# A change to a kernel

A Trainium2 kernel in Tile. Each change is traced through the code before it is run; then its result is given, and at the end why.

## The inputs

From the reference program:

~~~python
D_MODEL = 1024
BATCH = 1
SEQ = 4096
DEPTH = 1
MIX_WIDTH = D_MODEL
CONV_WIDTH = MIX_WIDTH // 2
ATTN_HEADS = 8
HEAD_DIM = (MIX_WIDTH - CONV_WIDTH) // ATTN_HEADS
ATTN_WIDTH = ATTN_HEADS * HEAD_DIM
CONV_K = 3
DILATED_CONFIGS = ((128, 1), (512, 4), (2048, 16))
Q_BLOCK = 128
NUM_BUCKETS = 32
MAX_DISTANCE = 1024
EPS = 1e-6
NEG = -1e30
kernel_name = "hybrid_shortconv_dilated_attn_block"
_drawn_inputs = setup_inputs
def setup_inputs(seed: int = 0) -> dict:
    key = jax.random.key(seed)
    ks = jax.random.split(key, 9)
    proj_cols = 4 * CONV_WIDTH + 4 * ATTN_WIDTH
    x = jax.random.normal(ks[0], (BATCH, SEQ, D_MODEL), jnp.float32)
    norm_w = 1.0 + 0.05 * jax.random.normal(ks[1], (D_MODEL,), jnp.float32)
    w_in = jax.random.normal(ks[2], (D_MODEL, proj_cols), jnp.float32) * D_MODEL ** -0.5
    conv_w = jax.random.normal(ks[3], (CONV_K, CONV_WIDTH), jnp.float32) * CONV_K ** -0.5
    conv_b = 0.01 * jax.random.normal(ks[4], (CONV_WIDTH,), jnp.float32)
    q_norm_w = 1.0 + 0.05 * jax.random.normal(ks[5], (HEAD_DIM,), jnp.float32)
    k_norm_w = 1.0 + 0.05 * jax.random.normal(ks[6], (HEAD_DIM,), jnp.float32)
    rel_bias = 0.5 * jax.random.normal(ks[7], (NUM_BUCKETS, ATTN_HEADS), jnp.float32)
    w_out = jax.random.normal(ks[8], (MIX_WIDTH, D_MODEL), jnp.float32) * MIX_WIDTH ** -0.5
    return {"x": x, "norm_w": norm_w, "w_in": w_in, "conv_w": conv_w, "conv_b": conv_b,
            "q_norm_w": q_norm_w, "k_norm_w": k_norm_w, "rel_bias": rel_bias, "w_out": w_out}
def setup_inputs(seed=0):
    import zlib
    import numpy as np
    out = dict(_drawn_inputs(seed))
    spreads = {}
    factors = {'conv_b': 8.0, 'q_norm_w': 8.0, 'k_norm_w': 8.0, 'rel_bias': 3.227}
    for name, (base, spread) in spreads.items():
        noise = np.random.default_rng([zlib.crc32(name.encode()), seed]).standard_normal(out[name].shape)
        drawn = base * np.exp(spread * noise) if base else spread * noise
        out[name] = __import__('jax').numpy.asarray(drawn.astype(out[name].dtype))
    for name, factor in factors.items():
        out[name] = (out[name] * factor).astype(out[name].dtype)
    return out
~~~

## The kernel

This version passes the check below. Parts that the changes do not touch are left out, as marked.

~~~python
import math
from contextlib import ExitStack
import concourse.bass as bass
import concourse.tile as tile
from concourse import mybir
from concourse._compat import with_exitstack
import concourse._compat as _compat
def _warn_once_fixed(msg, *args, **kwargs):
    kwargs.pop("level", None)
_compat.warn_once_per_call_stack = _warn_once_fixed
_compat.log.warn_once_per_call_stack = _warn_once_fixed
F32 = mybir.dt.float32
F32R = mybir.dt.float32r
F16 = mybir.dt.float16
I32 = mybir.dt.int32
AF = mybir.ActivationFunctionType
OP = mybir.AluOpType
AX = mybir.AxisListType
PSUM = bass.MemoryType.PSUM
DRAM = bass.MemoryType.DRAM
S = 4096
D = 1024
WC = 4 * D
H = 8
DH = 64
KT = D // 128
NT = S // 128
DILS = (1, 4, 16)
HALF = 64
NBK = 32
EPS = 1e-6
RW = 2 * (DH + 2)
P_SCALE = 16384.0
V_SCALE = 1024.0
QK_SCALE = 1024.0
BIG = 3.0e38
VEC = 383
def dap(t, off, dims):
    return bass.AP(tensor=t.tensor, offset=t.offset + off, ap=[list(d) for d in dims])
@with_exitstack
def tile_hybrid_block(
    ctx: ExitStack,
    tc: tile.TileContext,
    x: bass.AP,
    norm_w: bass.AP,
    w_in: bass.AP,
    conv_w: bass.AP,
    conv_b: bass.AP,
    q_norm_w: bass.AP,
    k_norm_w: bass.AP,
    rel_bias: bass.AP,
    w_out: bass.AP,
    onehot: bass.AP,
    out: bass.AP,
):
    nc = tc.nc
    ctx.enter_context(tc.manual_schedule())
    xf = x.rearrange("b s d -> (b s) d")
    of = out.rearrange("b s d -> (b s) d")
    dram = ctx.enter_context(tc.tile_pool(name="dram", bufs=1, space=DRAM))
    hT_d = [dram.tile([128, KT, 256], F32, name=f"hT{c}") for c in range(16)]
    qs_d = dram.tile([H, 128, S], F16, name="qs_d")
    ks_d = dram.tile([H, 128, S], F16, name="ks_d")
    v_d = dram.tile([S, H, 128], F16, name="v_d")
# ... lines 65 to 74 stand in the diff
    cvec = consts.tile([128, DH], F32, name="cvec")
    cw = consts.tile([128, 4, 4], F32, name="cw")
    wh = [wpool.tile([128, 512], F32R, name=f"wh{i}") for i in range(16)]
    wl = [wpool.tile([128, 512], F32R, name=f"wl{i}") for i in range(16)]
    hbh = [wpool.tile([128, KT, 256], F32R, name=f"hbh{i}") for i in range(2)]
    hbl = [wpool.tile([128, KT, 256], F32R, name=f"hbl{i}") for i in range(2)]
    def split(hi, lo, src, hi_eng, lo_eng):
        if hi_eng is nc.scalar:
            nc.scalar.activation(hi, src, AF.Copy)
        else:
# ... lines 85 to 91 stand in the diff
        got = {}
        def dma(n):
            got[n] = stage_in(pieces[n][2])
# ... lines 95 to 114 stand in the diff
        for i in range(8 * g, 8 * g + 8):
            kt, j = i // 2, i % 2
            src = w_out[kt * 128:(kt + 1) * 128, j * 512:(j + 1) * 512]
# ... lines 118 to 123 stand in the diff
    wl2 = [pa.tile([128, 512], F32R, name=f"wl2_{i}") for i in range(16)]
    vinv = pa.tile([128, 512], F32, name="vinv")
    mhalf = pa.tile([128, H], F32, name="mhalf")
    nc.vector.memset(mhalf, -0.5)
    XT = {}
    def load_x(t):
        XT[t] = pa.tile([128, D], F32, name="xt", bufs=2)
        nc.sync.dma_start(XT[t], xf[t * 128:(t + 1) * 128, :])
    load_x(0)
    nwc = pa.tile([128, KT], F32, name="nwc")
    nc.sync.dma_start(nwc, dap(norm_w, 0, [[1, 128], [128, KT]]))
# ... lines 135 to 141 stand in the diff
    ones = pa.tile([128, 128], F32R, name="ones")
    nc.vector.tensor_scalar(ones, jp, 0.0, 1.0, op0=OP.mult, op1=OP.add)
    def w_in_piece(cg, kt):
# ... lines 145 to 170 stand in the diff
        for g in range(2):
            p = ps.tile([128, 4, 128], F32, name=f"pxt{g}")
# ... lines 173 to 179 stand in the diff
            nc.gpsimd.tensor_tensor(lo[:, s], h32, hi[:, s].bitcast(F32), op=OP.subtract)
            nc.sync.dma_start(hT_d[t // 2][:, s, half], h32)
        HT[t] = (hi, lo)
    def mm(ts, j, hi_w, lo_w):
        out = [ps.tile([128, 512], F32, name=f"pd{(j + n) % 4}") for n in range(len(ts))]
        for kt in range(KT):
            for p, t in zip(out, ts):
                hi, lo = HT[t]
                nc.tensor.matmul(p, hi[:, kt, :], hi_w[kt], start=kt == 0, stop=False)
                nc.tensor.matmul(p, hi[:, kt, :], lo_w[kt], start=False, stop=False)
# ... lines 190 to 207 stand in the diff
    def stacks(t, which):
        p = ps.tile([128, H, 128], F16, name="pst", bufs=2)
        q16 = Q16.pop((t, which))
        for h in range(H):
            nc.tensor.transpose(p[:, h, :], q16[:, h, :], ident16)
        e = pa.tile([128, H, 128], F16, name="ste", bufs=2)
        nc.scalar.activation(e, p, AF.Copy)
        dst = qs_d if which == "q" else ks_d
        nc.sync.dma_start(dap(dst, t * 128, [[S, 128], [128 * S, H], [1, 128]]), e)
    def post_v(t, p):
        v16 = pa.tile([128, H, 128], F16, name="h16v")
        pv = p.rearrange("p (h d) -> p h d", h=H)
        nc.scalar.activation(v16[:, :, 0:DH], pv, AF.Copy)
        nc.vector.tensor_tensor(v16[:, :, DH:128], pv, v16[:, :, 0:DH], op=OP.subtract)
        nc.sync.dma_start(v_d[t * 128:(t + 1) * 128], v16)
    def post_z(t, p):
        th = pa.tile([128, 512], F32, name="wk", bufs=3)
        nc.scalar.activation(th, p, AF.Tanh, scale=0.5)
        sz = pa.tile([128, 512], F32, name="sz")
# ... lines 227 to 336 stand in the diff
        nc.sync.dma_start(cw[:, :, j], dap(conv_w, j * 512, [[1, 128], [128, 4]]))
    nc.sync.dma_start(cw[:, :, 3], dap(conv_b, 0, [[1, 128], [128, 4]]))
    nc.vector.tensor_scalar(cw, cw, 0.5, None, op0=OP.mult)
    HP = {}
    def load_h(n, g):
        if n < 32:
            h32 = pb.tile([128, 2, 256], F32, name="hb32", bufs=2)
            nc.sync.dma_start(h32, hT_d[n % 16][:, 2 * g:2 * g + 2])
            HP[n, g] = h32
    def split_h(n, g):
        if n < 32:
            s = slice(2 * g, 2 * g + 2)
            split(hbh[n % 2][:, s], hbl[n % 2][:, s], HP.pop((n, g)), nc.vector, nc.gpsimd)
    MB, GB = {}, {}
    bg = []
    todo = []
    def conv_tail(c, cg, m, gt):
        w = 257 if c == 15 else 256
        cc = pb.tile([128, 257], F32, name="cc")
        cy = pb.tile([128, 257], F32, name="cy", bufs=2)
        k = cw[:, cg, :]
        a = 1 if c == 0 else 0
        t0 = c * 256 - 1
        def f0():
            nc.vector.tensor_scalar(cc[:, :w], m[:, 0:w], k[:, 0:1], k[:, 3:4], op0=OP.mult, op1=OP.add)
        def f1():
            nc.vector.scalar_tensor_tensor(cc[:, :w], m[:, 1:1 + w], k[:, 1:2], cc[:, :w], op0=OP.mult, op1=OP.add)
        def f2():
            nc.vector.scalar_tensor_tensor(cc[:, :w], m[:, 2:2 + w], k[:, 2:3], cc[:, :w], op0=OP.mult, op1=OP.add)
            nc.gpsimd.tensor_tensor(cy[:, :w], cc[:, :w], gt[:, :w], op=OP.mult)
# ... lines 367 to 375 stand in the diff
            for g in range(2):
                cg = 2 * sweep + g
                m = pb.tile([128, 259], F32, name=f"mb{g}", bufs=2)
                gt = pb.tile([128, 257], F32, name=f"gb{g}", bufs=2)
                if c == 0:
                    nc.vector.memset(m[:, 0:2], 0.0)
                    nc.vector.memset(gt[:, 0:1], 0.0)
                else:
                    nc.vector.tensor_copy(m[:, 0:2], MB[g][:, 256:258])
                    nc.vector.tensor_copy(gt[:, 0:1], GB[g][:, 256:257])
                if c == 15:
                    nc.vector.memset(m[:, 258:259], 0.0)
                MB[g], GB[g] = m, gt
                cu = cs = None
                for e, j in enumerate((0, 2, 3, 1)):
                    p = ps.tile([128, 256], F32, name="pc", bufs=3)
                    for kt in range(KT):
                        wj = slice(j * 128, j * 128 + 128)
                        w_h, w_l = wh[g * 8 + kt][:, wj], wl[g * 8 + kt][:, wj]
                        nc.tensor.matmul(p, w_h, hi[:, kt, :], start=kt == 0, stop=False)
                        nc.tensor.matmul(p, w_h, lo[:, kt, :], start=False, stop=False)
                        nc.tensor.matmul(p, w_l, hi[:, kt, :], start=False, stop=kt == KT - 1)
                        if kt < KT - 1:
                            yield
                    if j == 0:
                        cu = pb.tile([128, 256], F32, name="cu")
                        nc.scalar.activation(cu, p, AF.Copy)
                    elif j == 2:
                        nc.vector.tensor_tensor(m[:, 2:258], p, cu, op=OP.mult)
                    elif j == 3:
                        ct = pb.tile([128, 256], F32, name="ct")
                        nc.scalar.activation(ct, p, AF.Tanh, scale=0.5)
                        cs = pb.tile([128, 256], F32, name="cs")
                        nc.vector.scalar_tensor_tensor(cs, ct, 1.0, p, op0=OP.add, op1=OP.mult)
                    else:
                        nc.vector.tensor_tensor(gt[:, 1:257], p, cs, op=OP.mult)
                        todo.extend(conv_tail(c, cg, m, gt))
                    if g == 0:
                        split_h(n + 1, e)
                        load_h(n + 1 + (e + 2) // 4, (e + 2) % 4)
                    yield
                if c == 15:
                    bg.extend(conv_w_tasks(1, g) if sweep == 0 else w_out_tasks(g))
    dense = conv_gen()
    state = dict(done=False, owed=0.0)
    def fill(n):
        state["owed"] += n
        while state["owed"] >= 1.0 and not state["done"]:
            state["owed"] -= 1.0
            if bg:
                bg.pop(0)()
            if todo:
                todo.pop(0)()
            try:
                next(dense)
            except StopIteration:
                state["done"] = True
    qs = [pb.tile([128, S], F16, name=f"qs{i}") for i in range(2)]
    ks = [pb.tile([128, S], F16, name=f"ks{i}") for i in range(2)]
    kx = [pb.tile([128, S], F16, name=f"kx{i}") for i in range(2)]
    bt = pb.tile([128, 3, 2, 256], F32, name="bt")
    def load_bias(pr, g):
        for i in range(2):
            nc.sync.dma_start(bt[:, g, i, :], dap(bv_d, ((2 * pr + i) * 3 + g) * 128 * VEC + 127, [[VEC - 1, 128], [1, 256]]))
    def load_stacks(pr, a, b):
        c = slice(a, b)
        for i in range(2):
            h = 2 * pr + i
            nc.sync.dma_start(qs[i][:, c], qs_d[h, :, c])
            nc.sync.dma_start(ks[i][:, c], ks_d[h, :, c])
            nc.sync.dma_start(kx[i][0:64, c], ks_d[h, 64:128, c])
            nc.sync.dma_start(kx[i][64:128, c], ks_d[h, 0:64, c])
    VR = H * 128
    def v_rows(pr, tok, dims):
        return dap(v_d, tok * VR + pr * 256, dims)
    def load_v(pr, g, grp):
        d = DILS[g]
        vt = pb.tile([128, 12, 256], F16, name="vt", bufs=2)
        if d == 16:
            r = grp * 4
            nc.sync.dma_start(vt[0:64, 0:4, :], v_rows(pr, r, [[16 * VR, 64], [VR, 4], [1, 256]]))
            nc.sync.dma_start(vt[:, 4:8, :], v_rows(pr, 16 * 64 + r, [[16 * VR, 128], [VR, 4], [1, 256]]))
            nc.sync.dma_start(vt[0:64, 8:12, :], v_rows(pr, 16 * 192 + r, [[16 * VR, 64], [VR, 4], [1, 256]]))
        elif d == 4:
            r = grp
            nc.sync.dma_start(vt[0:64, 0, :], v_rows(pr, r, [[4 * VR, 64], [1, 256]]))
            nc.sync.dma_start(vt[:, 1:8, :], v_rows(pr, 4 * 64 + r, [[4 * VR, 128], [512 * VR, 7], [1, 256]]))
            nc.sync.dma_start(vt[0:64, 8, :], v_rows(pr, 4 * 960 + r, [[4 * VR, 64], [1, 256]]))
        else:
            lo = 1 if grp == 0 else 0
            hi = 8 if grp == 3 else 9
            nc.sync.dma_start(vt[:, lo:hi, :], v_rows(pr, 128 * (8 * grp + lo) - 64, [[VR, 128], [128 * VR, hi - lo], [1, 256]]))
            if grp == 0:
                nc.sync.dma_start(vt[0:64, 0, :], v_rows(pr, 0, [[VR, 64], [1, 256]]))
            if grp == 3:
                nc.sync.dma_start(vt[0:64, 8, :], v_rows(pr, S - 64, [[VR, 64], [1, 256]]))
        return vt
    groups = [(pr, g, grp) for pr in range(4) for g in (0, 2, 1) for grp in range(4)]
    units = []
    for gi, (pr, g, grp) in enumerate(groups):
        d = DILS[g]
        for b in range(8):
            if d == 16:
                r, n, nb = grp * 4 + b // 2, b % 2, 2
                vidx = (b // 2 + 4 * n, b // 2 + 4 * n + 4)
            elif d == 4:
                r, n, nb, vidx = grp, b, 8, (b, b + 1)
            else:
                r, n, nb, vidx = 0, 8 * grp + b, 32, (b, b + 1)
            first, last = n == 0, n == nb - 1
            units.append(dict(pr=pr, g=g, d=d, grp=grp, gi=gi, b=b, r=r, q0=128 * n,
                              k0=128 * n - (0 if first else 64), kn=256 - 64 * first - 64 * last,
                              b0=64 if first else 0, vidx=vidx,
                              parts=[(0, 64 if first else 128), (64 if first else 128, 64 if last else 128)]))
    VT, OT, ST = {}, {}, {}
    def cols(d, r, a, n):
        return slice(r + d * a, r + d * (a + n - 1) + 1, d)
    def qk(u):
        U = units[u]
        if U["b"] == 0:
            OT[U["gi"]] = pb.tile([128, 8, 2, DH + 2], F32, name="ot", bufs=2)
        ot = OT[U["gi"]]
        p = ps.tile([128, 2, 256], F32, name="pS", bufs=2)
        L = pb.tile([128, 2, 256], F32, name="L", bufs=3)
        kn, b = U["kn"], U["b"]
        qc, kc = cols(U["d"], U["r"], U["q0"], 128), cols(U["d"], U["r"], U["k0"], kn)
        for i in range(2):
            nc.tensor.matmul(p[:, i, 0:kn], qs[i][:, qc], ks[i][:, kc], start=True, stop=False)
            nc.tensor.matmul(p[:, i, 0:kn], qs[i][:, qc], kx[i][:, kc], start=False, stop=True)
        for i in range(2):
            nc.vector.tensor_tensor_reduce(
                out=L[:, i, 0:kn], in0=p[:, i, 0:kn], in1=bt[:, U["g"], i, U["b0"]:U["b0"] + kn],
                scale=alpha, scalar=BIG, op0=OP.add, op1=OP.min, accum_out=ot[:, b, i, DH:DH + 1])
        for i in range(2):
            nc.scalar.activation(L[:, i, 0:kn], L[:, i, 0:kn], AF.Exp, scale=-1.0,
                                 bias=ot[:, b, i, DH:DH + 1], accum_out=ot[:, b, i, DH + 1:DH + 2])
        ST[u] = L
    def tr(u):
        U = units[u]
        L = ST[u]
        p = ps.tile([128, 2, 2, 128], F32, name="pT", bufs=2)
        hi = pb.tile([128, 2, 2, 128], F16, name="ph", bufs=2)
        lo = pb.tile([128, 2, 2, 128], F16, name="pl", bufs=2)
        for j, (c0, rows) in enumerate(U["parts"]):
            for i in range(2):
                nc.tensor.transpose(p[0:rows, j, i, :], L[:, i, c0:c0 + rows], identf)
        rr = [r for _, r in U["parts"]]
        pieces = [(128, slice(0, 2))] if rr == [128, 128] else [(rr[0], slice(0, 1)), (rr[1], slice(1, 2))]
        for rows, j in pieces:
            nc.scalar.activation(hi[0:rows, j], p[0:rows, j], AF.Copy, scale=P_SCALE)
        for rows, j in pieces:
            nc.vector.scalar_tensor_tensor(lo[0:rows, j], p[0:rows, j], P_SCALE, hi[0:rows, j],
                                           op0=OP.mult, op1=OP.subtract)
        ST[u] = (hi, lo)
    def av(u):
        U = units[u]
        hi, lo = ST.pop(u)
        vt = VT[U["gi"]]
        p = ps.tile([128, 2, DH], F32, name="pO")
        for i in range(2):
            seq = []
            for j, (_, rows) in enumerate(U["parts"]):
                v = vt[0:rows, U["vidx"][j], i * 128:i * 128 + 128]
                seq += [(hi[0:rows, j, i, :], v[:, 0:DH]), (hi[0:rows, j, i, :], v[:, DH:128]),
                        (lo[0:rows, j, i, :], v[:, 0:DH])]
            for n, (a, v) in enumerate(seq):
                nc.tensor.matmul(p[:, i, :], a, v, start=n == 0, stop=n == len(seq) - 1)
        ot = OT[U["gi"]]
        nc.scalar.activation(ot[:, U["b"], :, 0:DH], p, AF.Copy)
        if U["b"] == 7:
            g, grp, d = U["g"], U["grp"], U["d"]
            base, R = U["pr"] * RW, 4 * RW
            src = ot.rearrange("p b i e -> p b (i e)")
            if d == 16:
                for n in range(2):
                    dst = dap(o_d[g], (2048 * n + 4 * grp) * R + base, [[16 * R, 128], [R, 4], [1, RW]])
                    nc.sync.dma_start(dst, src[:, n:8:2, :])
            elif d == 4:
                nc.sync.dma_start(dap(o_d[g], grp * R + base, [[4 * R, 128], [512 * R, 8], [1, RW]]), src)
            else:
                nc.sync.dma_start(dap(o_d[g], 1024 * grp * R + base, [[R, 128], [128 * R, 8], [1, RW]]), src)
# ... lines 557 to 566 stand in the diff
    fill(start)
    qk(0)
    qk(1)
    for u in range(NU):
        U = units[u]
        if U["b"] == 0 and U["gi"] + 1 < len(groups):
            VT[U["gi"] + 1] = load_v(*groups[U["gi"] + 1])
        if u + 2 < NU:
            qk(u + 2)
        fill(per / 3)
        tr(u)
        fill(per / 3)
        if u > 0:
            av(u - 1)
        fill(per / 3)
        if state["done"]:
            for _ in range(4):
# ... lines 584 to 589 stand in the diff
                load_stacks(pr + 1, a, a + 1024)
                if U["b"] == 5:
                    load_stacks(pr + 1, 3072, S)
                    load_bias(pr + 1, 1)
            if U["grp"] == 0 and U["b"] == 0:
                load_bias(pr + 1, 0)
                load_bias(pr + 1, 2)
    av(NU - 1)
    while not state["done"]:
        fill(1)
    run_tasks(todo)
    run_tasks(bg)
    phB.close()
    pc = ctx.enter_context(tc.tile_pool(name="pc", bufs=1))
    ps = ctx.enter_context(tc.tile_pool(name="psC", bufs=1, space=PSUM))
    CL, Y, PR = {}, {}, {}
    def c_load(t):
        ot = pc.tile([128, 3, H, DH + 2], F32, name="co", bufs=4)
        r = slice(t * 128, (t + 1) * 128)
        yc = pc.tile([128, 4, 128], F32, name="cyc", bufs=4)
        nc.sync.dma_start(yc, dap(y_d, t * 128, [[S, 128], [128 * S, 4], [1, 128]]))
        for g in range(3):
            nc.sync.dma_start(ot[:, g].rearrange("p h e -> p (h e)"), o_d[g][r].rearrange("p a e -> p (a e)"))
        sz = pc.tile([128, 512], F32, name="csz", bufs=4)
        nc.sync.dma_start(sz, sz_d[r])
        xr = pc.tile([128, D], F32, name="cxr", bufs=4)
        nc.sync.dma_start(xr, xf[r])
        CL[t] = (ot, sz, yc, xr)
    def conv_part(t):
        yc = CL[t][2]
        hi = pc.tile([128, KT, 128], F32R, name="yh", bufs=3)
        lo = pc.tile([128, KT, 128], F32R, name="yl", bufs=3)
        split(hi[:, 0:4], lo[:, 0:4], yc, nc.scalar, nc.gpsimd)
        Y[t] = [hi, lo, None]
    def join(t):
        ot, sz, _, _ = CL[t]
        nm, dn = ot[:, :, :, DH], ot[:, :, :, DH + 1]
        mn = pc.tile([128, H], F32, name="jm", bufs=2)
        nc.vector.tensor_tensor(mn, nm[:, 0], nm[:, 1], op=OP.min)
        nc.vector.tensor_tensor(mn, mn, nm[:, 2], op=OP.min)
        w = pc.tile([128, 3, H], F32, name="jw", bufs=2)
        nc.vector.tensor_tensor(w, mn[:, None, :].to_broadcast([128, 3, H]), nm, op=OP.subtract)
        nc.scalar.activation(w, w, AF.Exp)
        dd = pc.tile([128, 3, H], F32, name="jd", bufs=2)
        nc.vector.tensor_tensor(dd, w, dn, op=OP.mult)
        den = pc.tile([128, H], F32, name="js", bufs=2)
        nc.vector.tensor_tensor(den, dd[:, 0], dd[:, 1], op=OP.add)
        nc.vector.tensor_tensor(den, den, dd[:, 2], op=OP.add)
        nc.vector.reciprocal(mn, den)
        nc.vector.tensor_tensor(w, w, mn[:, None, :].to_broadcast([128, 3, H]), op=OP.mult)
        a = []
        for g in range(3):
            ag = pc.tile([128, H, DH], F32, name=f"ja{g}", bufs=2)
            eng = nc.gpsimd if g == 2 else nc.vector
            eng.tensor_tensor(ag, ot[:, g, :, 0:DH], w[:, g, :, None].to_broadcast([128, H, DH]), op=OP.mult)
            a.append(ag)
        nc.vector.tensor_tensor(a[0], a[0], a[1], op=OP.add)
        nc.vector.tensor_tensor(a[0], a[0], a[2], op=OP.add)
        nc.vector.tensor_tensor(a[0], a[0], sz.rearrange("p (h e) -> p h e", h=H), op=OP.mult)
        Y[t][2] = a[0].rearrange("p h e -> p (h e)")
    def y_transpose(t):
        hi, lo, ya = Y[t]
        p = ps.tile([128, 4, 128], F32, name="py", bufs=2)
        for j in range(4):
            nc.tensor.transpose(p[:, j, :], ya[:, j * 128:(j + 1) * 128], identf)
        split(hi[:, 4:8], lo[:, 4:8], p, nc.scalar, nc.vector)
    def project(t, half):
        hi, lo, _ = Y[t]
        for j in range(2):
            if half == 0:
                PR[t, j] = ps.tile([128, 512], F32, name="pr", bufs=6)
            p = PR[t, j]
            for kt in range(4 * half, 4 * half + 4):
                w_h, w_l = wh[2 * kt + j], wl[2 * kt + j]
                nc.tensor.matmul(p, hi[:, kt, :], w_h, start=kt == 0, stop=False)
                nc.tensor.matmul(p, hi[:, kt, :], w_l, start=False, stop=False)
                nc.tensor.matmul(p, lo[:, kt, :], w_h, start=False, stop=kt == KT - 1)
        if half == 1:
            xr = CL.pop(t)[3]
            res = pc.tile([128, D], F32, name="res", bufs=2)
            for j in range(2):
                c = slice(j * 512, (j + 1) * 512)
                nc.vector.tensor_tensor(res[:, c], PR.pop((t, j)), xr[:, c], op=OP.add)
            nc.sync.dma_start(of[t * 128:(t + 1) * 128, :], res)
            Y.pop(t)
# ... lines 675 to 683 left out
    for t in range(NT):
        if t + 3 < NT:
            c_load(t + 3)
        if t + 2 < NT:
            conv_part(t + 2)
        if t >= 1 and t + 1 < NT:
            project(t + 1, 0)
        project(t, 1)
        if t + 1 < NT:
            y_transpose(t + 1)
        if t + 2 < NT:
            join(t + 2)
def _onehot():
    import numpy as np
    a = np.zeros((NBK + 1, 3, VEC), np.float32)
    hb, me = NBK // 2, NBK // 4
    for g, d in enumerate(DILS):
        for u in range(VEC):
            j = u - 191
            if abs(j) > HALF:
                a[NBK, g, u] = 1e30
# ... lines 705 to 709 left out
_INS = ['x', 'norm_w', 'w_in', 'conv_w', 'conv_b', 'q_norm_w', 'k_norm_w', 'rel_bias', 'w_out']
_OUTS = [((1, 4096, 1024), 'float32')]
def kernel(**inputs):
# ... lines 713 to 719 left out
    named = [(n, _np.ascontiguousarray(inputs[n])) for n in _INS] + [("onehot", _onehot())]
    for name, a in named:
        arrays[f"in_{name}_dram"] = a
        args.append(nc.dram_tensor(f"in_{name}_dram", a.shape, _mybir.dt.from_np(a.dtype), kind="ExternalInput").ap())
    for i, (shape, dtype) in enumerate(_OUTS):
        dt = _mybir.dt.from_np(_np.dtype(dtype))
        args.append(nc.dram_tensor(f"out_{i}_dram", shape, dt, kind="ExternalOutput").ap())
# ... lines 727 to 729 left out
    got = tuple(r.results[0][f"out_{i}_dram"] for i in range(len(_OUTS)))
    return got[0]
~~~

## The check

Each version is built for the chip and then run in the instruction-level simulator with its race detector on. The run must end, and the outputs must be finite and agree with the reference within bounds. A version can fail by a data race, a semaphore race, a deadlock, NaN or inf, wrong values, a read of memory that it has not written, or a refusal by the build. The simulator fills memory that was never written with NaN and refuses most reads of bytes that still belong to an earlier tile. Tile gives a tile its slot at its first write; tiles of one tag take their slots in the order in which the code first writes them, while other ready work may be reordered; a deadlock over slots is found when the kernel is built.

## Change 1, to the kernel above

~~~diff
--- before.py
+++ after.py
@@ -65,10 +65,11 @@
     sz_d = dram.tile([S, 512], F32, name="sz_d")
     y_d = dram.tile([4, 128, S], F32, name="y_d")
     o_d = [dram.tile([S, 4, RW], F32, name=f"o_d{g}") for g in range(3)]
+    vec_d = dram.tile([H, 3, VEC], F32, name="vec_d")
     bv_d = dram.tile([H, 3, 128, VEC], F32, name="bv_d")
     consts = ctx.enter_context(tc.tile_pool(name="consts", bufs=1))
     wpool = ctx.enter_context(tc.tile_pool(name="wpool", bufs=1))
-    stage = ctx.enter_context(tc.tile_pool(name="stage", bufs=3))
+    stage = [None]
     identf = consts.tile([128, 128], F32, name="identf")
     ident16 = consts.tile([128, 128], F16, name="ident16")
     alpha = consts.tile([128, 1], F32, name="alpha")
@@ -85,7 +86,7 @@
             hi_eng.tensor_copy(hi, src)
         lo_eng.tensor_tensor(lo, src, hi.bitcast(F32), op=OP.subtract)
     def stage_in(src):
-        st = stage.tile([128, 512], F32, name="wst")
+        st = stage[0].tile([128, 512], F32, name="wst")
         nc.sync.dma_start(st if len(src.ap) == 2 else st.rearrange("p (a b) -> p a b", a=src.ap[1][1]), src)
         return st
     def w_tasks(pieces):
@@ -95,20 +96,20 @@
         def spl(n):
             hi, lo, _, he, le = pieces[n]
             split(hi, lo, got.pop(n), he, le)
-        tasks = [lambda: dma(0), lambda: dma(1)]
+        tasks = [lambda n=n: dma(n) for n in range(3)]
         for n in range(len(pieces)):
             tasks.append(lambda n=n: spl(n))
-            if n + 2 < len(pieces):
-                tasks.append(lambda n=n: dma(n + 2))
+            if n + 3 < len(pieces):
+                tasks.append(lambda n=n: dma(n + 3))
         return tasks
-    def run_tasks(tasks):
-        for f in tasks:
-            f()
+    def run_tasks(tasks, n=None):
+        for _ in range(len(tasks) if n is None else min(n, len(tasks))):
+            tasks.pop(0)()
     def conv_w_tasks(sweep, g):
         pieces = []
         for kt in range(KT):
             src = dap(w_in, kt * 128 * WC + (2 * sweep + g) * 128, [[WC, 128], [512, 4], [1, 128]])
-            pieces.append((wh[g * 8 + kt], wl[g * 8 + kt], src, nc.scalar, nc.gpsimd))
+            pieces.append((wh[g * 8 + kt], wl[g * 8 + kt], src, nc.scalar, nc.gpsimd if kt % 2 else nc.vector))
         return w_tasks(pieces)
     def w_out_tasks(g):
         pieces = []
@@ -118,6 +119,7 @@
             pieces.append((wh[i], wl[i], src, nc.scalar, nc.gpsimd if i % 2 else nc.vector))
         return w_tasks(pieces)
     phA = ExitStack()
+    stage[0] = phA.enter_context(tc.tile_pool(name="stageA", bufs=4))
     pa = phA.enter_context(tc.tile_pool(name="pa", bufs=1))
     ps = phA.enter_context(tc.tile_pool(name="psA", bufs=1, space=PSUM))
     wh2 = [pa.tile([128, 512], F32R, name=f"wh2_{i}") for i in range(16)]
@@ -135,7 +137,7 @@
     cq = pa.tile([128, 3, DH], F32, name="cq")
     nc.sync.dma_start(cq[:, 0, :], dap(q_norm_w, 0, [[0, 128], [1, DH]]))
     nc.sync.dma_start(cq[:, 1, :], dap(k_norm_w, 0, [[0, 128], [1, DH]]))
-    jp = pa.tile([128, 128], I32, name="jp")
+    jp = pa.tile([128, 128], I32, name="wk", bufs=3)
     nc.gpsimd.iota(jp, pattern=[[1, 128]], base=0, channel_multiplier=-1)
     nc.vector.tensor_scalar(identf, jp, 0.0, None, op0=OP.is_equal)
     nc.vector.tensor_copy(ident16, identf)
@@ -145,26 +147,29 @@
         return w_in[kt * 128:(kt + 1) * 128, cg * 512:(cg + 1) * 512]
     def w_in_tasks(cg, hi, lo):
         return w_tasks([(hi[kt], lo[kt], w_in_piece(cg, kt), nc.scalar, nc.vector) for kt in range(KT)])
-    def rsqrt(ss, n, scale, mul, tag):
-        ms = pa.tile([128, n], F32, name="rs_m" + tag, bufs=2)
-        r0 = pa.tile([128, n], F32, name="rs_r" + tag, bufs=2)
-        tt = pa.tile([128, n], F32, name="rs_t" + tag, bufs=2)
+    def rsqrt1(ss, n, scale, tag):
+        ms = pa.tile([128, n], F32, name="rs_m" + tag, bufs=4)
+        r0 = pa.tile([128, n], F32, name="rs_r" + tag, bufs=4)
         nc.vector.tensor_scalar(ms, ss, scale, EPS, op0=OP.mult, op1=OP.add)
         nc.gpsimd.tensor_tensor(r0, ms, mhalf[:, :n], op=OP.pow)
+        return ms, r0
+    def rsqrt2(rs, mul):
+        ms, r0 = rs
+        tt = pa.tile(ms.shape, F32, name=f"rs_t{ms.shape[1]}", bufs=2)
         nc.vector.tensor_tensor(tt, r0, r0, op=OP.mult)
         nc.vector.tensor_tensor(tt, tt, ms, op=OP.mult)
         nc.vector.tensor_scalar(tt, tt, -0.5 * mul, 1.5 * mul, op0=OP.mult, op1=OP.add)
         nc.vector.tensor_tensor(r0, r0, tt, op=OP.mult)
         return r0
-    XN, HT = {}, {}
-    def stats(t):
-        xn = XT[t]
+    HT = {}
+    RX = {}
+    def stats1(t):
         sq = pa.tile([128, D], F16, name="xsq")
         ss = pa.tile([128, 1], F32, name="ssx", bufs=2)
-        nc.scalar.activation(sq, xn, AF.Square, accum_out=ss)
-        r = rsqrt(ss, 1, 1.0 / D, 1.0, "x")
-        nc.vector.tensor_scalar(xn, xn, r, None, op0=OP.mult)
-        XN[t] = xn
+        nc.scalar.activation(sq, XT[t], AF.Square, accum_out=ss)
+        RX[t] = rsqrt1(ss, 1, 1.0 / D, "x")
+    def stats2(t):
+        nc.vector.tensor_scalar(XT[t], XT[t], rsqrt2(RX.pop(t), 1.0), None, op0=OP.mult)
     def x_transpose(t):
         half = slice((t % 2) * 128, (t % 2) * 128 + 128)
         hi, lo = hbh[(t // 2) % 2][:, :, half], hbl[(t // 2) % 2][:, :, half]
@@ -173,7 +178,7 @@
             h32 = pa.tile([128, 4, 128], F32, name="h32", bufs=3)
             for k in range(4):
                 kt = 4 * g + k
-                nc.tensor.transpose(p[:, k, :], XN[t][:, kt * 128:(kt + 1) * 128], identf)
+                nc.tensor.transpose(p[:, k, :], XT[t][:, kt * 128:(kt + 1) * 128], identf)
             s = slice(4 * g, 4 * g + 4)
             nc.vector.tensor_tensor(h32, p, nwc[:, s, None].to_broadcast([128, 4, 128]), op=OP.mult)
             nc.scalar.activation(hi[:, s], h32, AF.Copy)
@@ -190,18 +195,22 @@
                 nc.tensor.matmul(p, lo[:, kt, :], hi_w[kt], start=False, stop=kt == KT - 1)
         return out
     Q16 = {}
-    def post_qk(t, which, p):
+    PQ = {}
+    def post_qk1(t, which, p):
         sq = pa.tile([128, 512], F32, name="wk", bufs=3)
         nc.scalar.activation(sq, p, AF.Square)
         ss = pa.tile([128, H], F32, name="ssq", bufs=2)
         nc.vector.tensor_reduce(ss, sq.rearrange("p (h d) -> p h d", h=H), axis=AX.X, op=OP.add)
-        r = rsqrt(ss, H, 1.0 / DH, 1.0 if which == "q" else QK_SCALE, "q")
+        PQ[t, which] = (p, rsqrt1(ss, H, 1.0 / DH, "q"))
+    def post_qk2(t, which):
+        p, rs = PQ.pop((t, which))
+        r = rsqrt2(rs, 1.0 if which == "q" else QK_SCALE)
         qn = pa.tile([128, H, DH], F32, name="wk", bufs=3)
         nc.vector.tensor_tensor(qn, p.rearrange("p (h d) -> p h d", h=H),
                                 r[:, :, None].to_broadcast([128, H, DH]), op=OP.mult)
         if which == "q":
             nc.vector.tensor_tensor(qn, qn, cvec[:, None, :].to_broadcast([128, H, DH]), op=OP.mult)
-        q16 = pa.tile([128, H, 128], F16, name="h16" + which, bufs=2 if which == "q" else 1)
+        q16 = pa.tile([128, H, 128], F16, name="h16" + which)
         nc.scalar.activation(q16[:, :, 0:DH], qn, AF.Copy)
         nc.vector.tensor_tensor(q16[:, :, DH:128], qn, q16[:, :, 0:DH], op=OP.subtract)
         Q16[t, which] = q16
@@ -227,110 +236,204 @@
         nc.vector.scalar_tensor_tensor(sz, th, 1.0, p, op0=OP.add, op1=OP.mult)
         nc.gpsimd.tensor_tensor(sz, sz, vinv, op=OP.mult)
         nc.sync.dma_start(sz_d[t * 128:(t + 1) * 128], sz)
-    def v_scale():
-        pcs = ps.tile([128, 512], F32, name="pxt0")
-        for kt in range(KT):
-            st = stage_in(w_in_piece(6, kt))
-            nc.scalar.activation(wh2[kt], st, AF.Abs, scale=nwc[:, kt:kt + 1])
-            nc.tensor.matmul(pcs, ones, wh2[kt], start=kt == 0, stop=kt == KT - 1)
-        vs = pa.tile([128, 512], F32, name="sz")
-        nc.vector.tensor_scalar(vinv, pcs, 1e-30, None, op0=OP.max)
-        nc.vector.reciprocal(vs, vinv)
-        nc.vector.tensor_scalar(vs, vs, V_SCALE, None, op0=OP.mult)
-        nc.vector.tensor_scalar(vinv, vinv, 0.5 / (V_SCALE * P_SCALE), None, op0=OP.mult)
-        return vs
-    def load_wv(vs):
-        for kt in range(KT):
-            st = stage_in(w_in_piece(6, kt))
-            nc.vector.tensor_tensor(st, st, vs, op=OP.mult)
-            split(wh2[kt], wl2[kt], st, nc.scalar, nc.vector)
-    def bias_rows():
-        rb = pa.tile([NBK + 1, H], F32, name="rb")
-        nc.vector.memset(rb, 1.0)
-        nc.sync.dma_start(rb[0:NBK, :], rel_bias)
-        ria = pa.tile([128, 1], F32, name="ria")
-        nc.vector.reciprocal(ria, alpha)
-        for g in range(3):
-            oh = pa.tile([128, 512], F32, name="wk", bufs=3)
-            bv = pa.tile([128, 512], F32, name="sz")
-            nc.sync.dma_start(oh[0:NBK + 1, 0:VEC], onehot[:, g, :])
-            p = ps.tile([128, 512], F32, name="pxt0")
-            nc.tensor.matmul(p[0:H, 0:VEC], rb, oh[0:NBK + 1, 0:VEC], start=True, stop=True)
-            nc.vector.tensor_scalar(bv[0:H, 0:VEC], p[0:H, 0:VEC], ria[0:H, :], BIG, op0=OP.mult, op1=OP.min)
-            nc.sync.dma_start(dap(bv_d, g * 128 * VEC, [[3 * 128 * VEC, H], [VEC, 128], [1, VEC]]),
-                              bv[0:H, None, 0:VEC].to_broadcast([H, 128, VEC]))
+    VS = {}
+    def v_scale_tasks():
+        pcs = ps.tile([128, 512], F32, name="pst", bufs=2)
+        got = {}
+        def dma(n):
+            got[n] = stage_in(w_in_piece(6, n))
+        def add(n):
+            nc.scalar.activation(wh2[n], got.pop(n), AF.Abs, scale=nwc[:, n:n + 1])
+        def fin():
+            for n in range(KT):
+                nc.tensor.matmul(pcs, ones, wh2[n], start=n == 0, stop=n == KT - 1)
+            vs = pa.tile([128, 512], F32, name="sz")
+            nc.vector.tensor_scalar(vinv, pcs, 1e-30, None, op0=OP.max)
+            nc.vector.reciprocal(vs, vinv)
+            nc.vector.tensor_scalar(vs, vs, V_SCALE, None, op0=OP.mult)
+            nc.vector.tensor_scalar(vinv, vinv, 0.5 / (V_SCALE * P_SCALE), None, op0=OP.mult)
+            VS[0] = vs
+        tasks = [lambda n=n: dma(n) for n in range(3)]
+        for n in range(KT):
+            tasks.append(lambda n=n: add(n))
+            if n + 3 < KT:
+                tasks.append(lambda n=n: dma(n + 3))
+        return tasks + [fin]
+    def w_v_tasks():
+        got = {}
+        def dma(n):
+            got[n] = stage_in(w_in_piece(6, n))
+        def spl(n):
+            st = got.pop(n)
+            nc.vector.tensor_tensor(st, st, VS[0], op=OP.mult)
+            split(wh2[n], wl2[n], st, nc.scalar, nc.vector)
+        tasks = [lambda n=n: dma(n) for n in range(3)]
+        for n in range(KT):
+            tasks.append(lambda n=n: spl(n))
+            if n + 3 < KT:
+                tasks.append(lambda n=n: dma(n + 3))
+        return tasks
+    rb = pa.tile([NBK + 1, H], F32, name="rb")
+    ria = pa.tile([128, 1], F32, name="ria")
+    def bias_rows(g):
+        if g == 0:
+            nc.vector.memset(rb, 1.0)
+            nc.sync.dma_start(rb[0:NBK, :], rel_bias)
+            nc.vector.reciprocal(ria, alpha)
+        oh = pa.tile([128, 512], F32, name="wk", bufs=3)
+        bv = pa.tile([128, 512], F32, name="sz")
+        nc.sync.dma_start(oh[0:NBK + 1, 0:VEC], onehot[:, g, :])
+        p = ps.tile([128, 512], F32, name="pxt0")
+        nc.tensor.matmul(p[0:H, 0:VEC], rb, oh[0:NBK + 1, 0:VEC], start=True, stop=True)
+        nc.vector.tensor_scalar(bv[0:H, 0:VEC], p[0:H, 0:VEC], ria[0:H, :], BIG, op0=OP.mult, op1=OP.min)
+        nc.sync.dma_start(vec_d[:, g, :], bv[0:H, 0:VEC])
+    def bias_copies(g):
+        nc.sync.dma_start(dap(bv_d, g * 128 * VEC, [[3 * 128 * VEC, H], [VEC, 128], [1, VEC]]),
+                          dap(vec_d, g * VEC, [[3 * VEC, H], [0, 128], [1, VEC]]))
     def first_chunk():
         for g in range(4):
             st = stage_in(hT_d[0][:, 2 * g:2 * g + 2])
             s = slice(2 * g, 2 * g + 2)
             split(hbh[0][:, s], hbl[0][:, s], st.rearrange("p (k a) -> p k a", k=2), nc.scalar, nc.vector)
-    stats(0)
+    def gains():
+        nc.vector.scalar_tensor_tensor(cq[:, 2, :], cq[:, 0, :], -0.125, cq[:, 1, :], op0=OP.mult, op1=OP.mult)
+        cab = pa.tile([128, DH], F32, name="cab")
+        nc.vector.scalar_tensor_tensor(cab, cq[:, 2, :], -1.0, cq[:, 2, :], op0=OP.mult, op1=OP.max)
+        cm = pa.tile([128, 2], F32, name="cm")
+        nc.vector.tensor_reduce(cm[:, 0:1], cab, axis=AX.X, op=OP.max)
+        nc.vector.tensor_scalar(cm[:, 0:1], cm[:, 0:1], 1e-30, None, op0=OP.max)
+        nc.vector.tensor_scalar(alpha, cm[:, 0:1], 1.0 / (QK_SCALE * QK_SCALE), None, op0=OP.mult)
+        nc.vector.reciprocal(cm[:, 1:2], cm[:, 0:1])
+        nc.vector.tensor_scalar(cvec, cq[:, 2, :], cm[:, 1:2], QK_SCALE, op0=OP.mult, op1=OP.mult)
+    WQ, WK, WV, WZ = (wh[0:8], wl[0:8]), (wh[8:16], wl[8:16]), (wh2[0:8], wl2[0:8]), (wh2[8:16], wl2[8:16])
     load_x(1)
-    run_tasks(w_in_tasks(4, wh[0:8], wl[0:8]))
+    tq = w_in_tasks(4, *WQ)
+    run_tasks(tq, 3)
+    stats1(0)
+    stats2(0)
     x_transpose(0)
-    stats(1)
+    run_tasks(tq, 2)
+    stats1(1)
+    run_tasks(tq, 2)
+    stats2(1)
     x_transpose(1)
-    nc.vector.scalar_tensor_tensor(cq[:, 2, :], cq[:, 0, :], -0.125, cq[:, 1, :], op0=OP.mult, op1=OP.mult)
-    cab = pa.tile([128, DH], F32, name="cab")
-    nc.vector.scalar_tensor_tensor(cab, cq[:, 2, :], -1.0, cq[:, 2, :], op0=OP.mult, op1=OP.max)
-    cm = pa.tile([128, 2], F32, name="cm")
-    nc.vector.tensor_reduce(cm[:, 0:1], cab, axis=AX.X, op=OP.max)
-    nc.vector.tensor_scalar(cm[:, 0:1], cm[:, 0:1], 1e-30, None, op0=OP.max)
-    nc.vector.tensor_scalar(alpha, cm[:, 0:1], 1.0 / (QK_SCALE * QK_SCALE), None, op0=OP.mult)
-    nc.vector.reciprocal(cm[:, 1:2], cm[:, 0:1])
-    nc.vector.tensor_scalar(cvec, cq[:, 2, :], cm[:, 1:2], QK_SCALE, op0=OP.mult, op1=OP.mult)
-    run_tasks(w_in_tasks(5, wh[8:16], wl[8:16]))
-    pq = mm((0, 1), 0, wh[0:8], wl[0:8])
-    vs = v_scale()
-    pk = mm((0, 1), 2, wh[8:16], wl[8:16])
-    run_tasks(w_in_tasks(7, wh2[8:16], wl2[8:16]))
+    run_tasks(tq)
     load_x(2)
-    for t in range(2):
-        post_qk(t, "q", pq[t])
-        post_qk(t, "k", pk[t])
-    load_wv(vs)
-    pz = mm((0, 1), 0, wh2[8:16], wl2[8:16])
+    load_x(3)
+    pq = mm((0, 1), 0, *WQ)
+    gains()
+    run_tasks(w_in_tasks(5, *WK))
+    pk = mm((0, 1), 2, *WK)
+    tz = w_in_tasks(7, *WZ)
+    run_tasks(tz, 3)
+    post_qk1(0, "q", pq[0])
+    post_qk1(1, "q", pq[1])
+    run_tasks(tz, 4)
+    post_qk2(0, "q")
+    run_tasks(tz, 2)
     stacks(0, "q")
+    post_qk2(1, "q")
+    run_tasks(tz)
+    pz = mm((0, 1), 0, *WZ)
+    tv = v_scale_tasks()
+    run_tasks(tv, 3)
+    post_qk1(0, "k", pk[0])
+    post_qk1(1, "k", pk[1])
+    stats1(2)
+    stats1(3)
+    post_qk2(0, "k")
+    stacks(1, "q")
+    stats2(2)
+    x_transpose(2)
+    run_tasks(tv, 4)
     stacks(0, "k")
-    load_x(3)
-    stats(2)
-    x_transpose(2)
+    post_qk2(1, "k")
+    stats2(3)
+    x_transpose(3)
+    run_tasks(tv, 4)
     for t in range(2):
         post_z(t, pz[t])
-    pv = mm((0, 1), 2, wh2[0:8], wl2[0:8])
-    stacks(1, "q")
     stacks(1, "k")
-    stats(3)
+    pq = mm((2, 3), 2, *WQ)
+    run_tasks(tv)
+    tv = w_v_tasks()
+    run_tasks(tv, 3)
+    post_qk1(2, "q", pq[0])
+    post_qk1(3, "q", pq[1])
+    pk = mm((2, 3), 0, *WK)
+    run_tasks(tv, 4)
+    post_qk2(2, "q")
+    run_tasks(tv, 4)
+    pz = mm((2, 3), 2, *WZ)
+    stacks(2, "q")
+    post_qk2(3, "q")
+    run_tasks(tv, 4)
+    post_qk1(2, "k", pk[0])
+    post_qk1(3, "k", pk[1])
+    post_qk2(2, "k")
+    run_tasks(tv)
+    load_x(4)
+    load_x(5)
+    pv = mm((0, 1), 0, *WV)
+    stacks(3, "q")
+    stacks(2, "k")
+    post_qk2(3, "k")
+    for t in range(2):
+        post_z(t + 2, pz[t])
+    stats1(4)
+    stats2(4)
+    x_transpose(4)
+    pv2 = mm((2, 3), 2, *WV)
+    stacks(3, "k")
     for t in range(2):
         post_v(t, pv[t])
-    pq = mm((2,), 0, wh[0:8], wl[0:8])[0]
-    for t in range(2, NT):
-        post_qk(t, "q", pq)
+    stats1(5)
+    stats2(5)
+    pq = mm((4,), 0, *WQ)[0]
+    for t in range(2):
+        post_v(t + 2, pv2[t])
+    tw = []
+    for t in range(4, NT):
+        if t == NT - 1:
+            tw = conv_w_tasks(0, 0)
+            run_tasks(tw, 3)
+        post_qk1(t, "q", pq)
         if t + 1 < NT:
             x_transpose(t + 1)
         if t + 2 < NT:
             load_x(t + 2)
-        pk = mm((t,), 1, wh[8:16], wl[8:16])[0]
-        post_qk(t, "k", pk)
-        pv = mm((t,), 2, wh2[0:8], wl2[0:8])[0]
+        post_qk2(t, "q")
+        run_tasks(tw, 6)
+        pk = mm((t,), 1, *WK)[0]
+        post_qk1(t, "k", pk)
+        run_tasks(tw, 6)
+        pv = mm((t,), 2, *WV)[0]
         stacks(t, "q")
+        post_qk2(t, "k")
+        if t == NT - 1:
+            run_tasks(tw)
+            tw = conv_w_tasks(0, 1)
+            run_tasks(tw, 9)
         post_v(t, pv)
         if t + 2 < NT:
-            stats(t + 2)
-        if t == NT - 1:
-            run_tasks(conv_w_tasks(0, 0))
-        pz = mm((t,), 3, wh2[8:16], wl2[8:16])[0]
+            stats1(t + 2)
+        pz = mm((t,), 3, *WZ)[0]
+        run_tasks(tw)
         post_z(t, pz)
+        if t + 2 < NT:
+            stats2(t + 2)
         if t + 1 < NT:
-            pq = mm((t + 1,), 0, wh[0:8], wl[0:8])[0]
+            pq = mm((t + 1,), 0, *WQ)[0]
         stacks(t, "k")
-        if t == 4:
-            bias_rows()
+        if 6 <= t < 9:
+            bias_rows(t - 6)
+        if 9 <= t < 12:
+            bias_copies(t - 9)
         if t == NT - 2:
             first_chunk()
-    run_tasks(conv_w_tasks(0, 1))
     phA.close()
     phB = ExitStack()
+    stage[0] = phB.enter_context(tc.tile_pool(name="stageB", bufs=3))
     pb = phB.enter_context(tc.tile_pool(name="pb", bufs=1))
     ps = phB.enter_context(tc.tile_pool(name="psB", bufs=1, space=PSUM))
     for j in range(3):
@@ -367,9 +470,9 @@
         def f3():
             nc.sync.dma_start(y_d[cg, :, t0 + a:t0 + w], cy[:, a:w])
         return [f0, f1, f2, f3]
+    load_h(1, 0)
+    load_h(1, 1)
     def conv_gen():
-        load_h(1, 0)
-        load_h(1, 1)
         for n in range(32):
             sweep, c = divmod(n, 16)
             hi, lo = hbh[n % 2], hbl[n % 2]
@@ -557,10 +660,6 @@
     load_stacks(0, 0, 1024)
     load_bias(0, 0)
     VT[0] = load_v(*groups[0])
-    for a in range(1024, S, 1024):
-        load_stacks(0, a, a + 1024)
-    load_bias(0, 2)
-    load_bias(0, 1)
     NU = len(units)
     start, tail = 32, 14
     per = (2048 - start) / (NU - tail)
@@ -584,6 +683,12 @@
                 if bg:
                     bg.pop(0)()
         pr = U["pr"]
+        if pr == 0 and U["g"] == 0 and U["grp"] == 0:
+            if 1 <= U["b"] < 4:
+                load_stacks(0, 1024 * U["b"], 1024 * U["b"] + 1024)
+            if U["b"] == 4:
+                load_bias(0, 2)
+                load_bias(0, 1)
         if pr < 3 and U["g"] == 1:
             if U["grp"] == 3 and U["b"] in (1, 3, 5):
                 a = {1: 0, 3: 1024, 5: 2048}[U["b"]]
~~~

### Trace

1. Hunks in order.
 - `vec_d` DRAM tile; `stage` becomes a list, tag `wst` (4 slots in A, 3 in B).
 - `w_tasks` prefetches three; `run_tasks` pops, with an optional count.
 - Half of the `conv_w_tasks` lo pieces move to VectorE.
 - `jp` moves to tag `wk`. `rsqrt` splits into `rsqrt1`/`rsqrt2` (tags `rs_m*`, `rs_r*`, `rs_t1`, `rs_t8`). `stats` and `post_qk` are halved; `h16q` drops to one slot.
 - `v_scale_tasks` (PSUM tag `pst`, tiles `wh2`, `vinv`, `sz`) and `w_v_tasks` replace `v_scale` and `load_wv`. `bias_rows(g)` goes through `vec_d`.
 - The prologue handles tiles 0 to 3 in pairs on `pd0..pd3`; the loop starts at 4.
 - Phase B: first `load_h` calls leave the generator; stack and bias loads are delayed.

2. Stage slots. With 8 pieces a list has 3 + 8 + 5 = 16 tasks, at most three loads unread. `tz` is run 3, 4, 2 and then to the end before `tv` is made. `w_v_tasks` is run 3+4+4+4 and then 1. Four slots hold three live tiles; in phase B three hold three. Both pools suffice.

3. Tag `wk`. `jp` is [128,128] I32, 512 bytes, in a slot of 2048 bytes. Its readers are `identf` and `ones`, both before any `sq` or `qn`. Each later `wk` tile is read only inside its own function.

4. `xt`, two slots. `load_x(2)` and `load_x(3)` follow `x_transpose(1)`; `load_x(4)` and `load_x(5)` follow `x_transpose(3)`. In the loop at t = 4, `x_transpose(5)` precedes `load_x(6)`, which takes tile 4's slot, already transposed. At the last trips the `t + 2 < NT` guard stops loads and stats together. These lifetimes fit.

5. `hbh`. `x_transpose(4)` overwrites half 0 of buffer 0. The last reader of tile 0 there is `pv = mm((0, 1), 0, *WV)`, issued earlier. At t = 30 `first_chunk()` fills buffer 0 while tiles 30 and 31 sit in buffer 1, since 15 % 2 = 1. No early overwrite.

6. PSUM in phase A: `pxt0`, `pxt1`, `pd0..pd3`, `pst` twice, 8 banks of 2 KiB. `pcs` is 512 fp32, one bank.

7. Does an `mm` take a bank whose tile is still to be read? `pq = mm((2, 3), 2, *WQ)` holds `pd2`, `pd3`. Then `pz = mm((2, 3), 2, *WZ)` first writes `pd3` before `post_qk2(3, "q")` has read `pq[1]`. TensorE must stall until VectorE's `qn` multiply for tile 3. That multiply needs `rsqrt2`, whose inputs come from the earlier `post_qk1(3, "q")`, and a `wk` slot released without TensorE. The `h16q` write does need `stacks(2, "q")`, which is behind `pz` on TensorE, but it comes after the multiply. There is no cycle. `pv = mm((0, 1), 0, *WV)` against `post_qk2(3, "k")` on `pd1` has the same shape: `qn` for tile 3 needs only earlier `post_qk1` results.

8. `h16q` and `h16k`, one slot each. The q order is post 0, stacks 0, post 1, stacks 1, post 2, stacks 2, post 3, stacks 3. The k order alternates likewise, and so does the loop. One slot is enough.

9. Who writes `vinv` before its first read? The only writers are in `fin`: `nc.vector.tensor_scalar(vinv, pcs, 1e-30, None, op0=OP.max)` and the later in-place scaling. The reader is in `post_z`: `nc.gpsimd.tensor_tensor(sz, sz, vinv, op=OP.mult)`. The list of `v_scale_tasks` is dma0, dma1, dma2, add0, dma3, add1, dma4, add2, dma5, add3, dma6, add4, dma7, add5, add6, add7, fin: 17 tasks, `fin` last.

10. Count the pops before the first `post_z`. `run_tasks(tv, 3)` follows `tv = v_scale_tasks()`. `run_tasks(tv, 4)` follows `x_transpose(2)`, making 7. `run_tasks(tv, 4)` follows `x_transpose(3)`, making 11, so the last task popped is dma6. Next stands `for t in range(2): post_z(t, pz[t])`. The remaining six tasks, `fin` among them, run only at `run_tasks(tv)` after `stacks(1, "k")` and `pq = mm((2, 3), 2, *WQ)`.

11. Could something else have filled `vinv`? It is allocated with `vinv = pa.tile([128, 512], F32, name="vinv")` and no memset follows, unlike `mhalf`. The removed version called `vs = v_scale()` well before its `post_z` calls. Dependencies are recorded as the code issues accesses, so `fin`'s later write cannot supply the earlier read; it would at most wait behind it. `post_z(0)` and `post_z(1)` therefore read a tile with no previous write, on every schedule.

12. Remaining places. `vs` in tag `sz` lives from `fin` to the last `spl`, with the `post_z` calls of tiles 2 and 3 after that. `bias_rows(g)` writes `vec_d[:, g]` at t = 6..8 and `bias_copies(g)` reads it at t = 9..11; phase B reads `bv_d` later. `conv_w_tasks(0, 0)` splits into WQ only after the last `pq` matmul was issued at t = 30, and `conv_w_tasks(0, 1)` into WK after `mm((t,), 1, *WK)` at t = 31. Stack columns from 1024 on load during b = 1..3 of the first group, whose highest key column is near 1088 at b = 7, so they arrive in time in code order. The d = 16 bias is loaded at b = 4, before its group.

13. The bank reuse in step 7 resolves without a cycle. The certain fault is that `vinv` is read by the first two `post_z` calls with 11 of 17 tasks done and `fin` not yet run. The forecast is a read of memory never written, reported at that GpSimd multiply or at build. If the read were let through, the NaN fill would reach rows 0 to 255 of `sz_d`, which makes NaN the secondary possibility.

Verdict before the run: it reads memory that it has not written, or goes out of bounds (chance of passing: 3 in 100).

### Result

The version read memory that it had not written, or went out of bounds.

~~~text
RuntimeError: Attempt to read data for sbuf tensor vinv_173 (id: 79) accessed memory that's uninitialized
~~~

## Trying a fix

Steps 9 to 11 found it: `vinv_173` is `vinv`, read by `post_z` before `fin`. The two calls must follow `fin`, but its `vs` would then hold the one `sz` slot they need. So here `vs` is made after them, from `vinv`.

~~~diff
--- before.py
+++ after.py
@@ -248,10 +248,6 @@
             for n in range(KT):
                 nc.tensor.matmul(pcs, ones, wh2[n], start=n == 0, stop=n == KT - 1)
-            vs = pa.tile([128, 512], F32, name="sz")
             nc.vector.tensor_scalar(vinv, pcs, 1e-30, None, op0=OP.max)
-            nc.vector.reciprocal(vs, vinv)
-            nc.vector.tensor_scalar(vs, vs, V_SCALE, None, op0=OP.mult)
             nc.vector.tensor_scalar(vinv, vinv, 0.5 / (V_SCALE * P_SCALE), None, op0=OP.mult)
-            VS[0] = vs
         tasks = [lambda n=n: dma(n) for n in range(3)]
         for n in range(KT):
@@ -261,4 +257,8 @@
         return tasks + [fin]
     def w_v_tasks():
+        vs = pa.tile([128, 512], F32, name="sz")
+        nc.vector.reciprocal(vs, vinv)
+        nc.vector.tensor_scalar(vs, vs, 0.5 / P_SCALE, None, op0=OP.mult)
+        VS[0] = vs
         got = {}
         def dma(n):
@@ -352,9 +352,9 @@
     x_transpose(3)
     run_tasks(tv, 4)
-    for t in range(2):
-        post_z(t, pz[t])
     stacks(1, "k")
     pq = mm((2, 3), 2, *WQ)
     run_tasks(tv)
+    for t in range(2):
+        post_z(t, pz[t])
     tv = w_v_tasks()
     run_tasks(tv, 3)
~~~

`fin` now writes `vinv` before either `post_z`. The `sz` order becomes the two outputs, `vs`, its last `spl`, then tiles 2 and 3, so one slot serves. `pd0` and `pd1` stay held until `pk = mm((2, 3), 0, *WK)`, which comes after both reads. The factors are powers of two, and 1e-30 times 2^-25 is still a normal fp32 value, so `vs` keeps its value. No tile is added. A later fault that the early stop hid is the main risk. Chance of passing: 87 in 100.

The patched version passed the check.

The pass confirms that `vinv` is written before both `post_z` calls, and that no slot deadlock or further fault shows in the build or the simulator. It settles nothing about the chip, and the order in which `vs` would hold the one `sz` slot before the two `post_z` calls was not run. The patch cures the fault: it moves two calls and derives `vs` from `vinv` after them. The popped task lists and the pairing of tiles stay.

## Why change 1 failed

The rule is program order: a write issued later in the code cannot supply an earlier read. In the earlier kernel `vs = v_scale()` ran at once and stood before every `post_z`, which protected `vinv`.

A chip would be harmed too: the gate of tiles 0 and 1, rows 0 to 255 of `sz_d`, would be multiplied by whatever SBUF held instead of the inverse of the V scaling (not run).

The trace in hindsight. The forecast was right, and by the real cause. Steps 9 to 11 decided it, and their counts hold on a recount. The doubt in step 7, a PSUM bank first written before its old tile's last reader is issued, is closed for the build and the simulator by the patched version, which keeps those lines. Step 12's `sz` lifetime, from `fin` on, held for the failing order only; in the patched version `vs` begins in `w_v_tasks`. The NaN of step 13 was not reached.

To carry over. When a helper that ran at once is cut into a task list popped by counts, count the pops before each consumer and confirm that the task writing its operand, here the last one, has run. If a consumer is then moved, recheck which single-slot tags it first writes while an older tile still has readers to come.
